# A change to a kernel

A Trainium2 kernel in raw Bass. Each change is traced through the code before it is run; then its result is given, and at the end why.

## The inputs

From the reference program:

~~~python
D_MODEL = 1024
BATCH = 1
SEQ = 256
DEPTH = 1
PLE_DIM = 256
D_POOL = 512
POOL_WINDOWS = (2, 4, 8, 16)
N_POOL_GROUPS = len(POOL_WINDOWS)
POOL_GROUP = D_POOL // N_POOL_GROUPS
D_ATTN = D_MODEL - D_POOL
N_HEADS = 8
HEAD_DIM = D_ATTN // N_HEADS
MOBA_BLOCK = 256
MOBA_TOPK = 3
Q_CHUNK = 32
NUM_BUCKETS = 32
MAX_DISTANCE = 128
D_FF = 2816
CONV_WIDTH = 3
EPS = 1e-6
D_IN = D_POOL + 3 * D_ATTN
DEPTH_2 = 2
CONV_WIDTH_2 = 512
CONV_K = 3
SWA_HEADS = 8
SWA_KV_HEADS = 2
SWA_HEAD_DIM = 64
WINDOW = 128
SWA_BLOCK = 128
GLA_HEADS = 4
GLA_DK = 64
GLA_DV = 128
GLA_GATE_RANK = 16
GLA_GATE_TAU = 16.0
GLA_CHUNK = 64
MLA_HEADS = 4
MLA_Q_RANK = 256
MLA_KV_RANK = 128
MLA_NOPE = 64
MLA_ROPE = 32
MLA_V = 128
MLA_BLOCK = 128
ROPE_THETA = 10000.0
D_FF_2 = ((-(-8 * D_MODEL // 3) + 255) // 256) * 256
ALPHA = (2.0 * DEPTH_2) ** 0.25
BETA = (8.0 * DEPTH_2) ** -0.25
LN_EPS = 1e-5
RMS_EPS = 1e-6
N_EVEN = (DEPTH_2 + 1) // 2
N_ODD = DEPTH_2 // 2
EVEN_IN = sum(EVEN_SPLITS)
def setup_inputs(seed=0):
    out = dict(first_inputs(seed))
    for name, value in second_inputs(seed + 1).items():
        if name != "x":
            out[name + "_2"] = value
    return out
def setup_inputs(seed=0):
    import zlib
    import numpy as np
    out = dict(_drawn_inputs(seed))
    spreads = {}
    factors = {'conv_b': 3.52,
     'ev_sinks_2': 8.0,
     'od_gla_w_gate_2': 3.902,
     'od_gla_b_gate_2': 8.0,
     'od_gla_norm_g_2': 8.0,
     'od_mla_q_norm_g_2': 8.0,
     'od_mla_kv_norm_g_2': 8.0}
    for name, (base, spread) in spreads.items():
        noise = np.random.default_rng([zlib.crc32(name.encode()), seed]).standard_normal(out[name].shape)
        drawn = base * np.exp(spread * noise) if base else spread * noise
        out[name] = __import__('jax').numpy.asarray(drawn.astype(out[name].dtype))
    for name, factor in factors.items():
        out[name] = (out[name] * factor).astype(out[name].dtype)
    return out
~~~

## The kernel

This version passes the check below. Parts that the changes do not touch are left out, as marked.

~~~python
from contextlib import ExitStack
import math
import numpy as np
import concourse.bass as bass
from concourse import mybir
F32 = mybir.dt.float32
F32R = mybir.dt.float32r
U8 = mybir.dt.uint8
ALU = mybir.AluOpType
ACT = mybir.ActivationFunctionType
AX_X = mybir.AxisListType.X
P = 128
SEQ = 256
D = 1024
NCH = D // P
PLE = 256
HEADS, DH = 8, 64
D_FF = 2816
NFF = D_FF // P
ALPHA = 4.0 ** 0.25
RMS_EPS, LN_EPS = 1e-6, 1e-5
BUCKETS, MAX_DISTANCE = 32, 128
GLA_H, GLA_CHUNK, GLA_TAU = 4, 64, 16.0
MLA_H, MLA_QK = 4, 96
NEG, LOWEST = -1e30, -3e38
UNIT = 1024
SLOTS = 6
# ... lines 28 to 58 left out
class Cursor:
    def __init__(self):
        self.n, self.turn, self.per = 0, None, 0
    def at(self, more=0):
        n = self.n + more
        return n if self.turn is None else self.turn * self.per + n
    def enter(self, turn, per):
        self.turn, self.per, self.start = turn, per, self.n
# ... lines 67 to 69 left out
class Chain:
    def __init__(self, eng, sem):
        self.eng, self.sem, self.count = eng, sem, Cursor()
    def done(self, ins):
        self.count.n += 1
        return ins.then_inc(self.sem, 1)
    def settle(self):
        self.eng.wait_ge(self.sem, self.count.at())
def build(nc, d, out):
    with ExitStack() as ctx:
        def sb(name, shape, dt=F32):
            return ctx.enter_context(nc.sbuf_tensor(name, shape, dt))
# ... lines 82 to 84 left out
        w_hi = sb("w_hi", [P, SLOTS, UNIT], F32R)
        w_lo = sb("w_lo", [P, SLOTS, UNIT], F32R)
        x_wide = sb("x", [P, NCH + NCH * SEQ])
        first_gain, x = x_wide[:, 0:NCH], x_wide[:, NCH:].rearrange("p (c t) -> p c t", c=NCH)
# ... lines 89 to 98 stand in the diff
        vtok = sb("vtok", [P, 2, 512])
        rinv = sb("rinv", [P, 512])
        tok_var = sb("tok_var", [P, 8])
# ... lines 102 to 108 left out
        bias = sb("bias", [P, HEADS, 384])
# ... lines 110 to 119 left out
        alpha_gain = sb("alpha_gain", [P, 8])
        alpha_shift = sb("alpha_shift", [P, 8])
# ... lines 122 to 142 left out
        h_fp, gate, conv, gate_n = (proj[:, i:i + 2, :] for i in (0, 2, 4, 6))
# ... lines 144 to 154 left out
        gained = sq[:, :, :].rearrange("p a b -> p (a b)").rearrange("p (t n) -> p t n", t=2)
        result = y[:, :, :].rearrange("p a b -> p (a b)").rearrange("p (t n) -> p t n", t=2)
        wide = bias[:, :, :].rearrange("p a b -> p (a b)")
# ... lines 158 to 164 left out
        names = """vec_loaded consts_loaded late_loaded pool_const table_ready table_copied table_stored bias_loaded
            pair_scored pair_read pair_shift pair_exp pair_scaled pair_turned pair_copied pair_summed v_turned
            head_loaded head_hi head_lo split_hi_done split_done units_done sq_ready sq_summed mean_done
            stat_done var_ready tok_rinv_ready spread_done x_chunk x_ready norm_hi operand_ready z_ready centred evac
            row_sq_ready row_var_ready last_loaded row_root_ready rows_dve rows_act rows_turned
            pooled pool_mixed mix_ready conv_done gate_act h_ready scaled
# ... lines 171 to 177 stand in the diff
        EV_IN, EV_EVEN, EV_ODD = 0, 14, 14 + 19
        x_loaded = [sem(f"x_loaded_{i}") for i in range(4)]
        STATISTICS = (2, 2, 2, 2, 4, 8, 2)
        x_mean_sb = x_sum[:, 1, :]
        def bank(b, a=0, n=512):
            return ps[:, b, a:a + n]
        def chunk(b, c):
            return ps[:, b, c * SEQ:c * SEQ + SEQ]
        def acc(c):
            return chunk(c // 2, c % 2)
        def pair(t, i):
# ... lines 189 to 194 stand in the diff
            return chunk(c // 2, c % 2) if c < 4 else chunk(2 + c % 4, 0)
        def odd_bank(c):
            return 4 + c if c < 2 else c % 4
        def bank2(b):
            return ps[:, b, :].rearrange("p (c t) -> p c t", c=2)
        def vcol(name, c, n=1):
            at = VEC[name] + c
            return vec[:, at:at + n]
        def fp(ap):
            return ap.bitcast(F32)
        def over(ap, n):
            return ap.unsqueeze(1).to_broadcast([ap.shape[0], n, ap.shape[1]])
# ... lines 207 to 217 left out
        def _(sp):
            sp.dma_start(x_wide[:, 0:NCH + 2 * SEQ], d["x_first"]).then_inc(x_loaded[0], 16)
            sp.dma_start(raw[:, 0, 0:512], d["stream"][0][:, 0:512]).then_inc(S["head_loaded"], 16)
            sp.dma_start(raw[:, 0, 512:], d["stream"][0][:, 512:]).then_inc(raw_loaded[0], 16)
            for i in range(1, 4):
                sp.dma_start(pair(x, i), d["x"][i - 1]).then_inc(x_loaded[i], 16)
# ... lines 224 to 230 left out
            with sp.Fori(1, rounds) as r:
                at = [sp.snap(r * SLOTS + s) for s in range(SLOTS)]
# ... lines 233 to 248 left out
        def _(pool):
            own = Chain(pool, S["x_own"])
            def chained(ins):
                own.done(ins)
                own.settle()
# ... lines 254 to 280 left out
            def chunk_passed(j):
                if j is not None:
                    pool.wait_ge(S["h_ready"], j)
            def sum_x(j=None):
                chunk_passed(j)
                chained(pool.tensor_tensor(x_sum[:], pair(x, 0), pair(x, 1), ALU.add))
                chained(pool.tensor_tensor(x_sum[:], x_sum[:], pair(x, 2), ALU.add))
                chunk_passed(j and j + 1)
                chained(pool.tensor_tensor(x_sum[:], x_sum[:], pair(x, 3), ALU.add))
                chained(pool.tensor_tensor(x_sum[:, 0, :], x_sum[:, 0, :], x_sum[:, 1, :], ALU.add))
                chained(pool.tensor_copy(sum_hi, x_sum[:, 0, :]))
                pool.tensor_tensor(sum_lo, x_sum[:, 0, :], fp(sum_hi), ALU.subtract).then_inc(S["x_summed"], 1)
            def centre_x(n):
                pool.wait_ge(S["x_mean_copied"], n)
# ... lines 295 to 310 stand in the diff
            norms = [0]
            row_roots(0)
            inverse_root(1)
            row_roots(1)
            pool.wait_ge(S["operand_ready"], 16)
# ... lines 316 to 322 stand in the diff
            norms[0] += 1
            inverse_root(4)
            pool.wait_ge(S["vop_lo"], 4)
            centre_x(3)
# ... lines 327 to 334 stand in the diff
        def _(pe):
            unit, sq_count, hidden, head_count = Cursor(), Cursor(), Cursor(), Cursor()
            def take():
                pe.wait_ge(S["split_done"], unit.at(1))
                return unit.n % SLOTS
            def given(last):
                last.then_inc(S["units_done"], 1)
                unit.n += 1
            def three(o, wh, wl, xh, xl, start, stop, **kw):
                pe.matmul(o, wh, xh, start=start, stop=False, **kw)
                pe.matmul(o, wh, xl, start=False, stop=False, **kw)
                return pe.matmul(o, wl, xh, start=False, stop=stop, **kw)
            def head_unit(i):
                def product(w, operand, c, k, start=False):
                    at = (2 * c + k) * P
# ... lines 350 to 373 left out
            def first_chunks(o, p, operand, hi=op_hi, lo=op_lo):
                outs = ((o, unit.n % SLOTS), (p, (unit.n + 1) % SLOTS))
                pe.wait_ge(S["split_done"], unit.at(2))
# ... lines 377 to 447 left out
            def row_part(ahead, xh, xl, t, last=False):
                pe.wait_ge(S["split_done"], unit.at(ahead + 1))
# ... lines 450 to 457 left out
                if last and t:
                    m.then_inc(S["units_done"], 2)
# ... lines 460 to 484 left out
            def mean_of_x(o):
                x_means[0] += 1
                x_sums[0] += 1
                pe.wait_ge(S["x_summed"], x_sums[0])
                pe.wait_ge(S["mean_rounded"], 1)
                pe.matmul(o, mean_r[:], sum_hi, start=True, stop=False)
                pe.matmul(o, mean_r[:], sum_lo, start=False, stop=True).then_inc(S["x_mean"], 1)
            x_means, x_sums = [0], [0]
            def mean_from_row(o):
                x_means[0] += 1
                pe.matmul(o, w_gate[:, 256:384], proj[0:33, 2, :], start=True, stop=True).then_inc(S["x_mean"], 1)
# ... lines 496 to 503 left out
            def square_mean(b, chunks=2):
                def src(c):
# ... lines 506 to 508 left out
                    return sq[:, c, :]
                token_means(b, [(0, 0, [lambda c=c: src(c) for c in (0, 1, 4)[:chunks]])])
            sums = [0]
            def spread(places):
                spreads[0] += 1
                pe.wait_ge(S["tok_rinv_ready"], spreads[0])
                for i, (col, b, at) in enumerate(places):
                    m = pe.transpose(bank(b, at, P), tok_rinv[:, col:col + 1].to_broadcast([P, P]), ident[:])
                m.then_inc(S["spread_done"], 1)
            spreads = [0]
            def add_residual():
                for c in range(NCH):
                    if c % 2 == 0:
                        pe.wait_ge(S["x_centred"], 12 + c // 2 + 1)
# ... lines 523 to 533 stand in the diff
                j, start, stat = hidden.n, 4 if shifted else 2, 0 if shifted else 4
                first_chunks(bank(start, 0, n), bank(start + 1, 0, n), operand, hi, lo)
                pe.wait_ge(S[free[0]], free[1])
                ahead = 1 if shifted else 0
                out_chunk(bank(6, 0, n), hi, lo, ks=range(ahead))
                square_mean(stat, 2 if shifted else 3)
                out_chunk(bank(6, 0, n), hi, lo, ks=range(ahead, ahead + 4))
                spread([(0, stat, SEQ), (1, stat, SEQ + P)])
                out_chunk(bank(6, 0, n), hi, lo, ks=range(ahead + 4, NCH))
                if not shifted:
                    pe.wait_ge(S["ple_evac"], 2)
                out_chunk(bank(7, 0, n), hi, lo)
                pe.wait_ge(S["rinv_copied"], scaled)
                down(0, j + 1, first=True)
# ... lines 548 to 570 stand in the diff
                    add_residual()
                    pe.wait_ge(S["h_ready"], j + NFF)
                    row_part(1, h_hi[:, 1, :], h_lo[:, 1, :], 0, last=True)
                    row_part(0, h_hi[:, 0, :], h_lo[:, 0, :], 1)
                    row_part(1, h_hi[:, 1, :], h_lo[:, 1, :], 1, last=True)
                else:
                    down(0, j + NFF - 1)
                    down(1, j + NFF, last=True)
                hidden.n += NFF
# ... lines 580 to 703 left out
            pe.wait_ge(S["x_mean_copied"], 1)
# ... lines 705 to 731 left out
            def span_pair(i):
# ... lines 733 to 737 left out
                for a in range(2):
                    for t in range(2):
                        at = 2 * i + (2 * t if i == 3 else 0)
                        both = spans[:, at:at + 2, :].rearrange("p l k -> p (l k)")
# ... lines 742 to 802 left out
            pe.wait_ge(S["vop_lo"], 4)
# ... lines 804 to 818 left out
            pe.wait_ge(S["x_mean_copied"], 3)
# ... lines 820 to 891 left out
            pe.wait_ge(S["x_mean_copied"], 3)
# ... lines 893 to 895 left out
        def _(act):
            own = Chain(act, S["act_step"])
            unit, split, head_count, hidden = (Cursor() for _ in range(4))
            def split_hi(between=None):
                s, turn = split.n % SLOTS, split.n // SLOTS
                act.wait_ge(raw_loaded[s], 16 * turn + 16 if split.turn is None else split.turn * 16 + (16 * turn + 16))
                if split.turn is not None or split.n >= SLOTS:
                    act.wait_ge(S["units_done"], split.at(1 - SLOTS))
# ... lines 904 to 914 left out
            def split_hi_by_half():
                act.wait_ge(S["head_loaded"], 16)
                act.activation(w_hi[:, 0, 0:512], raw[:, 0, 0:512], ACT.Copy).then_inc(S["head_hi"], 1)
                act.wait_ge(raw_loaded[0], 16)
                act.activation(w_hi[:, 0, 512:], raw[:, 0, 512:], ACT.Copy).then_inc(S["split_hi_done"], 1)
                split.n += 1
            def step(ahead=True, between=None):
                if ahead:
                    split_hi(between)
                unit.n += 1
            def unit_done():
                act.wait_ge(S["units_done"], unit.at())
# ... lines 927 to 933 left out
            def squares(i, src):
                act.activation(pair(sq, i), src, ACT.Square).then_inc(S["sq_ready"], 1)
# ... lines 936 to 944 left out
            def operand_piece(dst, src, ready, i):
                act.wait_ge(S[ready], seen[ready] + i + 1)
                act.activation(pair(dst, i), pair(src, i), ACT.Copy).then_inc(S["norm_hi"], 2)
            def operand_hi(src, gain=None):
                for c in range(NCH):
                    if gain is None:
                        act.wait_ge(S["x_chunk"], NCH + c + 1)
# ... lines 952 to 960 left out
            def normed_operand(gain, shift, layer):
                accs[0] += 3
                act.wait_ge(S["units_done"], unit.at(-2))
                act.activation(op_hi_wide[:, :, SEQ:], vcol(shift, layer * 8, 8).unsqueeze(2).to_broadcast([P, NCH, 2]),
                               ACT.Copy).then_inc(S["shift_hi"], 1)
# ... lines 966 to 974 left out
            def copy_mean(n, b=6):
                act.wait_ge(S["x_mean"], n)
                act.activation(x_mean_sb, chunk(b, 0), ACT.Copy).then_inc(S["x_mean_copied"], 1)
            def copy_out(dst, src, func=ACT.Copy, scale=1.0):
                act.activation(dst, src, func, scale=scale).then_inc(S["evac"], 1)
            def pair_exp(g, sink):
# ... lines 981 to 984 left out
                for b, cols in enumerate((slice(0, P), slice(P, 384))):
                    for e in range(2):
                        i = 2 * b + e
                        m = act.activation(pair_logit[:, r, e, cols], pair_logit[:, r, e, cols], ACT.Exp,
                                           bias=pair_stat[:, r, i:i + 1], accum_out=pair_stat[:, r, 4 + i:5 + i])
# ... lines 990 to 995 left out
            def pair_attention(g, values_ready, sink=False):
# ... lines 997 to 1010 left out
                    pair_copy(g + 2)
                step()
                step()
# ... lines 1014 to 1058 stand in the diff
                act.wait_ge(x_loaded[i], 16)
                for c in (2 * i, 2 * i + 1):
                    act.activation(op_hi[:, c, :], x[:, c, :], ACT.Copy, scale=first_gain[:, c:c + 1]
                                   ).then_inc(S["norm_hi"], 1)
# ... lines 1063 to 1066 left out
            for i in range(4):
                squares(i, pair(x, i))
            for c in range(16):
# ... lines 1070 to 1073 left out
                if c == 12:
# ... lines 1075 to 1077 left out
                    act.activation(p_hi[:], pt[:], ACT.Copy).then_inc(S["p_hi_done"], 1)
                    act.activation(mean_r[:], mean_w[:, 0, :], ACT.Copy).then_inc(S["mean_rounded"], 1)
            v_units = unit.n
            def moba_values_ready():
                act.wait_ge(S["units_done"], v_units)
# ... lines 1083 to 1100 left out
            for c in range(NCH):
                step()
                unit_done()
                act.activation(sq[:, c, :], chunk(gate_bank(c), 0), ACT.Sigmoid).then_inc(S["sig_done"], 1)
# ... lines 1105 to 1108 left out
            for c in range(18):
                step()
                unit_done()
                copy_out(proj[:, c, :] if c < 16 else (swa_k, swa_v)[c - 16], chunk(c % 4, 0),
                         scale=DH ** -0.5 if 12 <= c < 16 else 1.0)
                if c == 9:
                    copy_mean(1)
            def swa_values_ready():
                act.wait_ge(S["v_turned"], 1)
# ... lines 1118 to 1124 stand in the diff
                if i > 2:
                    act.wait_ge(S["faded"], i - 2)
                at = (i + 1) % 2 * P
                src = ps[:, 6:8, :].rearrange("p a (t k) -> p a t k", t=2)[:, :, :, at:at + P]
                act.activation(gee[:, i % 2, :].rearrange("p (a t k) -> p a t k", a=2, t=2), src, ACT.Exp,
                               scale=1.0 / GLA_TAU).then_inc(S["fade"], 1)
            def normed_x(i):
                act.wait_ge(S["x_scaled"], i + 1)
                for k in (2 * i, 2 * i + 1):
                    act.activation(x[:, k, :], sq[:, k, :], ACT.Identity, bias=vcol("ln_ffn_b", k),
                                   scale=vcol("ln_ffn_g", k)).then_inc(S["x_normed"], 1)
            def load_exp():
                act.activation(first[:], minus_half[:, 0:1], ACT.Exp)
            for c in range(10):
# ... lines 1139 to 1141 left out
                if c == 3:
# ... lines 1143 to 1147 left out
                    act.activation(soft, soft, ACT.Ln, bias=1.0).then_inc(S["softplus_done"], 1)
# ... lines 1149 to 1162 left out
                if c == 7:
                    for i in range(4):
                        act.wait_ge(S["x_normed"], 8 + 2 * i + 2)
                        act.activation(pair(mix_hi, i), pair(x, i), ACT.Copy).then_inc(S["vop_hi"], 1)
                if c == 8:
                    act.wait_ge(S["evac"], EV_ODD + 8)
                    own.done(act.activation(sq[:, 4:6, :], proj[:, 0:2, :], ACT.Square))
                    act.activation(sq[:, 6, :], proj[:, 3, :], ACT.Square).then_inc(S["mla_sq"], 1)
# ... lines 1171 to 1185 left out
            for b in range(2):
                m = act.activation(mq[0:64, 2 * b:2 * b + 2, :], ps[0:64, b, :].rearrange("p (c t) -> p c t", c=2), ACT.Copy,
                                   scale=MLA_QK ** -0.5)
# ... lines 1189 to 1194 left out
            for a in range(2):
                act.activation(pair(sq, a), bank2(2 + a), ACT.Square).then_inc(S["gla_sq"], 1)
# ... lines 1197 to 1199 left out
            for i in range(2):
                step()
                unit_done()
                act.activation(proj[:, 10 + i, :], chunk(7 - i, 0), ACT.Silu).then_inc(S["gr_done"], 1)
# ... lines 1204 to 1218 left out
            act.wait_ge(S["pair_summed"], 9)
            act.activation(mix_hi[:, 4:6, :], ps[:, 4:6, 0:SEQ], ACT.Copy).then_inc(S["mla_mix_hi"], 1)
            pair_copy(9)
# ... lines 1222 to 1228 stand in the diff
                               accum_out=row_sq[:, b:b + 1]).then_inc(S["row_sq_ready"], 1)
            assert unit.n == UNITS and split.n == UNITS, (unit.n, split.n)
        @block.vector
        def _(dve):
            own = Chain(dve, S["dve_step"])
            unit, split, stats, hidden, head_count, ln = (Cursor() for _ in range(6))
            hi_n, means = [0], [0]
            def split_lo():
                s = split.n % SLOTS
                dve.wait_ge(S["split_hi_done"], split.at(1))
                if centred(split.n):
                    m = dve.scalar_tensor_tensor(w_lo[:, s, :], raw[:, s, :], row_mean[:, s:s + 1], fp(w_hi[:, s, :]),
                                                 ALU.add, ALU.subtract)
                else:
                    m = dve.tensor_tensor(w_lo[:, s, :], raw[:, s, :], fp(w_hi[:, s, :]), ALU.subtract)
                m.then_inc(S["split_done"], 1)
                split.n += 1
            def split_lo_left():
                s = split.n % SLOTS
                dve.wait_ge(S["split_hi_done"], split.at(1))
# ... lines 1249 to 1262 left out
            def step(ahead=True):
                if ahead:
                    split_lo()
                unit.n += 1
            def unit_done():
                dve.wait_ge(S["units_done"], unit.at())
            def chained(ins):
                own.done(ins)
                own.settle()
# ... lines 1272 to 1292 left out
            def hand_statistic(b, eps):
# ... lines 1294 to 1298 left out
                dve.tensor_scalar(tok_var[:, 0:n], bank(b, 0, n), eps, None, ALU.add).then_inc(S["var_ready"], 1)
# ... lines 1300 to 1308 left out
            def post_norm(n, gain, eps, operand=None):
                def variance(t):
                    dve.wait_ge(S["row_sq_ready"], 4 * n + 2 * t + 2)
                    dve.tensor_scalar(row_var[:, t:t + 1], row_sq[:, 2 * t:2 * t + 1], row_sq[:, 2 * t + 1:2 * t + 2],
                                      eps(t), ALU.add, ALU.add).then_inc(S["row_var_ready"], 1)
# ... lines 1314 to 1344 left out
            def last_layer_norm(n):
                def piece(v, t, f):
                    return v[:, t, f * 512:f * 512 + 512]
                def variance(t):
                    dve.wait_ge(S["row_sq_ready"], 4 * n + 2 * t + 2)
                    dve.tensor_scalar(row_var[:, t:t + 1], row_sq[:, 2 * t:2 * t + 1], row_sq[:, 2 * t + 1:2 * t + 2],
                                      LN_EPS, ALU.add, ALU.add).then_inc(S["row_var_ready"], 1)
                def gain(t, f):
# ... lines 1353 to 1373 left out
            def layer_norm(gain, shift, layer, between=None):
                k = ln.n
                ln.n += 1
                dve.wait_ge(S["shift_hi"], k + 1)
# ... lines 1378 to 1382 left out
                dve.wait_ge(S["x_centred"], 4 * k + 4)
# ... lines 1384 to 1394 left out
            def put_mix(c, n, src, to_hi=mix_hi, to_lo=mix_lo):
                hi, lo = to_hi[:, c:c + n, :], to_lo[:, c:c + n, :]
                chained(dve.tensor_copy(hi, src))
                dve.tensor_tensor(lo, src, fp(hi), ALU.subtract).then_inc(S["mix_ready"], n)
            def sinks_of(g):
                at = VEC["sinks"] + g % 4
# ... lines 1401 to 1439 left out
            def pair_mix(g, turned):
# ... lines 1441 to 1445 left out
                dve.tensor_tensor(lo, src, fp(hi), ALU.subtract).then_inc(S["mix_ready"], 1)
# ... lines 1447 to 1470 left out
            def copy_rinv(b):
                rinvs[0] += 1
                dve.wait_ge(S["spread_done"], stats.n)
                dve.tensor_copy(rinv[:, 0:SEQ], chunk(b, 1)).then_inc(S["rinv_copied"], 1)
                dve.wait_ge(S["rinv_copied"], rinvs[0])
            rinvs = [0]
# ... lines 1477 to 1488 stand in the diff
                        eps = RMS_EPS if convolve else LN_EPS
                        hand_statistic(4 if convolve else 0, eps)
                        dve.wait_ge(S["tok_rinv_ready"], stats.n)
                        step()
                        copy_rinv(4 if convolve else 0)
                    for part in range(2):
                        if begins:
                            if part:
# ... lines 1497 to 1503 stand in the diff
                                chained(dve.tensor_tensor(g, chunk(up, 0), rinv[:, 0:SEQ], ALU.mult))
                                chained(dve.tensor_scalar(conv[:, c, :], g, wcol(2 * NFF, j), wcol(3 * NFF, j),
                                                          ALU.mult, ALU.add))
                                chained(dve.scalar_tensor_tensor(conv[:, c, 1:], g[:, 0:SEQ - 1], wcol(NFF, j),
                                                                 conv[:, c, 1:], ALU.mult, ALU.add))
                                dve.scalar_tensor_tensor(conv[:, c, 2:], g[:, 0:SEQ - 2], wcol(0, j), conv[:, c, 2:],
                                                         ALU.mult, ALU.add).then_inc(S["conv_done"], 1)
                            else:
                                own.done(dve.tensor_tensor(g, chunk(up, 0), rinv[:, 0:SEQ], ALU.mult))
                                dve.tensor_copy(shift_col[:, c:c + 1], bank(4 + 2 * c, SEQ, 1)
                                                ).then_inc(S["conv_done"], 1)
                    unit_done()
# ... lines 1516 to 1521 stand in the diff
                        chained(dve.scalar_tensor_tensor(h_fp[:, c, :], conv[:, c, :], bank(5 + 2 * c, SEQ, 1),
                                                         gate[:, c, :], ALU.add, ALU.mult))
                    chained(dve.tensor_copy(h_hi[:, c, :], h_fp[:, c, :]))
                    dve.tensor_tensor(h_lo[:, c, :], h_fp[:, c, :], fp(h_hi[:, c, :]), ALU.subtract
                                      ).then_inc(S["h_ready"], 1)
                    if begins:
                        split_lo()
                        if convolve:
# ... lines 1530 to 1556 stand in the diff
            for i in range(4):
                if i == 0:
                    split_lo_by_half()
# ... lines 1560 to 1563 left out
                for c in (2 * i, 2 * i + 1):
                    m = dve.scalar_tensor_tensor(op_lo[:, c, :], x[:, c, :], first_gain[:, c:c + 1], fp(op_hi[:, c, :]),
                                                 ALU.mult, ALU.subtract)
# ... lines 1567 to 1577 left out
            for c in range(16):
# ... lines 1579 to 1618 left out
                if c == 14:
                    dve.wait_ge(S["pool_mixed"], 1)
                    for g in range(4):
                        src = chunk(g // 2, g % 2)
                        chained(dve.tensor_scalar(mix_hi[:, g, :], src, vcol("pool_scale", g), None, ALU.mult))
                        dve.scalar_tensor_tensor(mix_lo[:, g, :], src, vcol("pool_scale", g), fp(mix_hi[:, g, :]),
                                                 ALU.mult, ALU.subtract).then_inc(S["mix_ready"], 1)
# ... lines 1626 to 1704 left out
            def scaled_x(i):
                dve.tensor_tensor(pair(sq, i), pair(y, i), over(rinv[:, 0:SEQ], 2), ALU.mult).then_inc(S["x_scaled"], 1)
            for c in range(10):
# ... lines 1708 to 1728 left out
                if c == 4:
                    dve.wait_ge(S["softplus_done"], 1)
                    dve.scalar_tensor_tensor(log_gate, bank(7), 0.0, soft, ALU.min, ALU.subtract).then_inc(S["gate_summed"], 1)
                    scaled_x(2)
                    dve.wait_ge(S["gate_hi"], 1)
                    dve.tensor_tensor(log_lo, log_gate, fp(log_hi), ALU.subtract).then_inc(S["gate_split"], 1)
# ... lines 1735 to 1741 left out
                if c == 7:
                    for i in range(4):
                        dve.wait_ge(S["vop_hi"], i + 1)
                        dve.tensor_tensor(pair(mix_lo, i), pair(x, i), fp(pair(mix_hi, i)), ALU.subtract
                                          ).then_inc(S["vop_lo"], 1)
# ... lines 1747 to 1758 left out
            dve.tensor_copy(rinv[:], bank(0)).then_inc(S["rinv_ready"], 1)
# ... lines 1760 to 1776 left out
            turned, scale = sq[lo_q, 4:8, :], MLA_QK ** -0.5
# ... lines 1778 to 1786 left out
            dve.tensor_tensor(mq[lo_q, :, :], mq[lo_q, :, :], turned, ALU.add).then_inc(S["rope_done"], 1)
# ... lines 1788 to 1813 left out
            dve.tensor_tensor(mix_lo[:, 4:6, :], ps[:, 4:6, 0:SEQ], fp(mix_hi[:, 4:6, :]), ALU.subtract
# ... lines 1815 to 1818 left out
            dve.wait_ge(S["pair_summed"], 10)
            put_mix(6, 2, ps[:, 4:6, 0:SEQ])
            step()
# ... lines 1822 to 1828 stand in the diff
    k, n = w.shape
    t = w.reshape(k // P, P, n // P, P)
    if per_chunk == "out":
# ... lines 1832 to 1835 left out
def token_units(w):
    k, n = w.shape
    per = UNIT // n
    return w.reshape(k // P // per, per, P, n).transpose(0, 2, 1, 3).reshape(-1, P, UNIT)
def feed_forward_units(w_gate, w_up, w_down):
    g, u, dn = units_of(w_gate, "out"), units_of(w_up, "out"), units_of(w_down, "in")
    order = [g[0], u[0], g[1], u[1]]
    for j in range(2, NFF):
        order += [dn[j - 2], g[j], u[j]]
    return np.stack(order + [dn[NFF - 2], dn[NFF - 1]])
def stream_of(i):
# ... lines 1847 to 1861 left out
    mean = np.full((D, 1), 1.0 / D, np.float32)
# ... lines 1863 to 1919 left out
def arrays_of(i):
# ... lines 1921 to 1931 left out
    gate = np.concatenate([i["od_gla_w_gate_2"][0], np.zeros((16, 256), np.float32), i["od_gla_b_gate_2"]], 0)
# ... lines 1933 to 1948 left out
~~~

## The check

Each version is built for the chip and then run in the instruction-level simulator with its race detector on. The run must end, and the outputs must be finite and agree with the reference within bounds. A version can fail by a data race, a semaphore race, a deadlock, NaN or inf, wrong values, a read of memory that it has not written, or a refusal by the build. The simulator fills memory that was never written with NaN and refuses most reads of bytes that still belong to an earlier tile.

## Change 1, to the kernel above

~~~diff
--- before.py
+++ after.py
@@ -89,10 +89,10 @@
         op_hi_wide = sb("op_hi", [P, NCH, SEQ + 2], F32R)
         op_lo_wide = sb("op_lo", [P, NCH, SEQ + 2], F32R)
         op_hi, op_lo = op_hi_wide[:, :, 0:SEQ], op_lo_wide[:, :, 0:SEQ]
-        mix_hi = sb("mix_hi", [P, NCH, SEQ], F32R)
-        mix_lo = sb("mix_lo", [P, NCH, SEQ], F32R)
-        p_hi = sb("p_hi", [P, 2, SEQ], F32R)
-        p_lo = sb("p_lo", [P, 2, SEQ], F32R)
+        mix = sb("mix", [P, 2, NCH, SEQ], F32R)
+        mix_hi, mix_lo = mix[:, 0], mix[:, 1]
+        p_both = sb("p_both", [P, 2, 2, SEQ], F32R)
+        p_hi, p_lo = p_both[:, 0], p_both[:, 1]
         y = sb("y", [P, NCH, SEQ])
         sq = sb("sq", [P, NCH, SEQ])
         proj = sb("proj", [P, 16, SEQ])
@@ -171,7 +171,7 @@
             mean_rounded p_hi_done p_split ple_done ple_evac sig_done gate_z softplus_done gate_summed gate_hi gate_split spans_rounded span_done fade faded faded_cleared
             level_done level_kept v_copied gla_out gla_sq gla_copied gla_normed gr_done
             mla_sq mla_normed rinv_ready mla_hi mla_split rope_done mla_evac mla_mix_hi
-            shift_hi x_own x_scaled x_normed x_summed x_mean x_mean_copied x_centred vop_hi vop_lo
+            shift_hi x_own x_scaled x_normed normed_hi normed_lo alpha_made x_summed x_mean x_mean_copied x_centred vop_hi vop_lo
             act_step dve_step result_ready acc_done rinv_copied out_stored""".split()
         S = {n: sem(n) for n in names}
         raw_loaded = [sem(f"raw_loaded_{s}") for s in range(SLOTS)]
@@ -189,6 +189,9 @@
             return t[:, 2 * i:2 * i + 2, :]
         def turned_apart(c):
             return chunk(4 + c // 2, c % 2) if c < 6 else chunk(1, c % 2)
+        def normed(c, n=1):
+            both = mix[:, :, 2 + c:2 + c + n, :] if c < 6 else p_both[:, :, c - 6:c - 6 + n, :]
+            return both if n > 1 else both[:, :, 0, :]
         def gate_bank(c):
             return (4, 5, 2, 3, 0, 1, 2, 3)[c]
         def in_out(c):
@@ -295,16 +298,7 @@
                 for i in range(4):
                     pool.tensor_tensor(pair(x, i), pair(x, i), over(x_mean_sb, 2), ALU.subtract
                                        ).then_inc(S["x_centred"], 1)
-            def normed_x(gain, shift, scaled, j):
-                pool.wait_ge(S["rinv_copied"], scaled)
-                for i in range(4):
-                    chunk_passed(j + 2 + i)
-                    own.done(pool.tensor_tensor(pair(sq, i), pair(y, i), over(rinv[:, 0:SEQ], 2), ALU.mult))
-                own.settle()
-                for c in range(NCH):
-                    chunk_passed(j + 6 + c)
-                    pool.tensor_scalar(x[:, c, :], sq[:, c, :], gain[:, c:c + 1], shift[:, c:c + 1], ALU.mult, ALU.add
-                                       ).then_inc(S["x_normed"], 1)
+            def sum_normed_x(j):
                 norms[0] += 1
                 pool.wait_ge(S["x_normed"], 8 * norms[0])
                 sum_x(j + 14)
@@ -316,7 +310,7 @@
             sum_x()
             centre_x(1)
             inverse_root(2)
-            normed_x(vcol("ln_mix_g", 0, 8), vcol("ln_mix_b", 0, 8), 2, NFF)
+            sum_normed_x(NFF)
             centre_x(2)
             pool.memset(faded[0], 0.0).then_inc(S["faded_cleared"], 1)
             inverse_root(3)
@@ -327,8 +321,9 @@
             inverse_root(5)
             inverse_root(6)
             own.done(pool.tensor_scalar(alpha_gain[:], vcol("ln_mix_g", 8, 8), ALPHA, None, ALU.mult))
-            chained(pool.tensor_scalar(alpha_shift[:], vcol("ln_mix_b", 8, 8), ALPHA, None, ALU.mult))
-            normed_x(alpha_gain, alpha_shift, 4, 2 * NFF)
+            own.settle()
+            pool.tensor_scalar(alpha_shift[:], vcol("ln_mix_b", 8, 8), ALPHA, None, ALU.mult).then_inc(S["alpha_made"], 1)
+            sum_normed_x(2 * NFF)
             centre_x(4)
             row_roots(2)
         @block.tensor
@@ -523,11 +518,20 @@
                     for t in range(2):
                         pe.matmul(ps[:, 2 * t + c // 4, c % 4 * P:c % 4 * P + P], x[:, c, t * P:t * P + P], ident[:],
                                   start=False, stop=False, is_transpose=True, skip_group_check=True)
+            norms = [0]
             def feed_forward(operand, free, scaled, shifted=True, final=False):
                 hi, lo, n = (op_hi_wide, op_lo_wide, SEQ + 2) if shifted else (op_hi, op_lo, SEQ)
                 def up(c):
                     out_chunk(bank(4 + 2 * c, 0, n), hi, lo)
                     out_chunk(bank(5 + 2 * c, 0, n), hi, lo)
+                def up_normed(c):
+                    for b in (4 + 2 * c, 5 + 2 * c):
+                        s = take()
+                        for k in range(NCH):
+                            w, x_both = slice(k * P, k * P + P), normed(k)
+                            m = three(bank(b, 0, SEQ), w_hi[:, s, w], w_lo[:, s, w], x_both[:, 0, :], x_both[:, 1, :],
+                                      k == 0, k == NCH - 1)
+                        given(m)
                 def down(c, j, first=False, last=False):
                     pe.wait_ge(S["h_ready"], j)
                     (in_chunk if shifted and not final else row_chunk)(h_hi[:, c, :], h_lo[:, c, :], first, last)
@@ -548,23 +552,35 @@
                 up(0)
                 down(1, j + 2)
                 up(1)
-                turns = NFF // 2 - 3
+                later = up
+                if shifted:
+                    down(0, j + 3)
+                    up(0)
+                    down(1, j + 4)
+                    up(1)
+                    norms[0] += 1
+                    later = up_normed
+                done = 2 if shifted else 0
+                turns = (NFF - done) // 2 - 3
                 with pe.Fori(0, turns) as i:
                     unit.enter(i, 6)
-                    down(0, i * 2 + (j + 3))
-                    up(0)
-                    down(1, i * 2 + (j + 4))
-                    up(1)
+                    down(0, i * 2 + (j + 3 + done))
+                    if shifted:
+                        pe.wait_ge(S["normed_hi"], NCH * norms[0])
+                        pe.wait_ge(S["normed_lo"], 4 * norms[0])
+                    later(0)
+                    down(1, i * 2 + (j + 4 + done))
+                    later(1)
                     unit.leave(turns)
                 down(0, j + NFF - 3)
-                up(0)
+                later(0)
                 if shifted:
                     pe.wait_ge(S["h_ready"], j + NFF - 2)
                     mean_of_x(chunk(6, 0))
                 down(1, j + NFF - 2)
                 if shifted:
                     pe.wait_ge(S["x_mean_copied"], x_means[0])
-                up(1)
+                later(1)
                 if final:
                     pe.wait_ge(S["h_ready"], j + NFF - 1)
                     row_part(0, h_hi[:, 0, :], h_lo[:, 0, :], 0)
@@ -1014,45 +1030,64 @@
                 pair_copy(g + 3)
                 step()
                 step()
-            def feed_forward(convolve, late=0, mean=0):
+            def normed_pair(i, gain, shift, own_gain, own_shift):
+                act.wait_ge(S["x_scaled"], 4 * normed_n[0] + i + 1)
+                for c in (2 * i, 2 * i + 1):
+                    act.activation(normed(c)[:, 0, :], sq[:, c, :], ACT.Identity, bias=shift[:, c:c + 1],
+                                   scale=gain[:, c:c + 1]).then_inc(S["normed_hi"], 1)
+                    act.activation(x[:, c, :], sq[:, c, :], ACT.Identity, bias=own_shift[:, c:c + 1],
+                                   scale=own_gain[:, c:c + 1]).then_inc(S["x_normed"], 1)
+            normed_n = [0]
+            def feed_forward(convolve, late=0, mean=0, norm=None):
                 j0 = hidden.n
-                def hidden_chunk(c, j):
+                def hidden_chunk(c, j, whole=False):
                     for part in range(2):
                         step(ahead=not (late and isinstance(j, int) and j == NFF - 1))
-                    act.wait_ge(S["conv_done"], j + (j0 + 1))
+                    if whole:
+                        act.wait_ge(S["units_done"], unit.at(-1))
+                    else:
+                        act.wait_ge(S["conv_done"], j + (convs[0] + 1))
                     if convolve:
                         m = act.activation(gate[:, c, :], conv[:, c, :], ACT.Gelu_apprx_tanh)
+                    elif whole:
+                        m = act.activation(gate[:, c, :], bank(4 + 2 * c, 0, SEQ), ACT.Silu)
                     else:
                         m = act.activation(gate[:, c, :], gate_n[:, c, :], ACT.Silu, bias=shift_col[:, c:c + 1])
                     m.then_inc(S["gate_act"], 1)
+                    if norm and isinstance(j, int) and 2 <= j < 6:
+                        normed_pair(j - 2, *norm)
                 hidden_chunk(0, 0)
                 hidden_chunk(1, 1)
-                step()
-                hidden_chunk(0, 2)
-                step()
-                hidden_chunk(1, 3)
-                turns = NFF // 2 - 3
+                for j in range(2, 4 if convolve else 6):
+                    step()
+                    hidden_chunk(j % 2, j)
+                done = 0 if convolve else 2
+                turns = (NFF - done) // 2 - 3
+                if norm:
+                    normed_n[0] += 1
                 per = sum(centred(split.n + i) for i in range(6))
                 with act.Fori(0, turns) as i:
                     unit.enter(i, 6)
                     split.enter(i, 6)
                     own.count.enter(i, per)
                     step()
-                    hidden_chunk(0, i * 2 + 4)
+                    hidden_chunk(0, i * 2 + (4 + done), whole=not convolve)
                     step()
-                    hidden_chunk(1, i * 2 + 5)
+                    hidden_chunk(1, i * 2 + (5 + done), whole=not convolve)
                     unit.leave(turns)
                     split.leave(turns)
                     own.count.leave(turns)
                 step()
-                hidden_chunk(0, NFF - 2)
+                hidden_chunk(0, NFF - 2, whole=not convolve)
                 if mean:
                     copy_mean(mean)
                 step()
-                hidden_chunk(1, NFF - 1)
+                hidden_chunk(1, NFF - 1, whole=not convolve)
                 step(ahead=not late)
                 step(ahead=not late)
                 hidden.n = j0 + NFF
+                convs[0] += NFF if convolve else 6
+            convs = [0]
             act.wait_ge(S["pool_const"], 1)
             own.done(act.activation(first[:], mean_w[:, 0, 0:1], ACT.Copy))
             for i in range(4):
@@ -1118,7 +1153,8 @@
                 copy_out(vtok[:, :, 0:P], bank(6, 0, SEQ).rearrange("p (t n) -> p t n", t=2))
             pair_attention(4, swa_values_ready, sink=True)
             normed_operand("ln_mix_g", "ln_mix_b", 0)
-            feed_forward(False, mean=2)
+            layer_gain, layer_shift = vcol("ln_mix_g", 0, 8), vcol("ln_mix_b", 0, 8)
+            feed_forward(False, mean=2, norm=(layer_gain, layer_shift, layer_gain, layer_shift))
             normed_operand("ln_ffn_g", "ln_ffn_b", 0)
             def fade(i):
                 act.wait_ge(S["span_done"], (i + 1) // 2)
@@ -1222,7 +1258,9 @@
             for _ in range(5):
                 step()
             normed_operand("ln_mix_g", "ln_mix_b", 1)
-            feed_forward(False, late=2, mean=4)
+            act.wait_ge(S["alpha_made"], 1)
+            feed_forward(False, late=2, mean=4,
+                         norm=(vcol("ln_mix_g", 8, 8), vcol("ln_mix_b", 8, 8), alpha_gain, alpha_shift))
             for b in range(4):
                 acc_complete(b)
                 act.activation(wide[:, b * 512:b * 512 + 512], bank(b), ACT.Square, scale=D ** -0.5,
@@ -1477,12 +1515,25 @@
             def split_p():
                 dve.wait_ge(S["p_hi_done"], 1)
                 dve.tensor_tensor(p_lo[:], pt[:], fp(p_hi[:]), ALU.subtract).then_inc(S["p_split"], 1)
-            def feed_forward(convolve, late=0, deferred=False):
+            def scaled_pair(i):
+                dve.tensor_tensor(pair(sq, i), pair(y, i), over(rinv[:, 0:SEQ], 2), ALU.mult).then_inc(S["x_scaled"], 1)
+            def normed_lo_pair(i, scaled_by):
+                dve.wait_ge(S["x_normed"], (NCH * 2 if scaled_by else 0) + 2 * i + 2)
+                dve.wait_ge(S["normed_hi"], NCH * normed_n[0] + 2 * i + 2)
+                both = normed(2 * i, 2)
+                if scaled_by:
+                    m = dve.scalar_tensor_tensor(both[:, 1], pair(x, i), 1.0 / scaled_by, fp(both[:, 0]),
+                                                 ALU.mult, ALU.subtract)
+                else:
+                    m = dve.tensor_tensor(both[:, 1], pair(x, i), fp(both[:, 0]), ALU.subtract)
+                m.then_inc(S["normed_lo"], 1)
+            normed_n = [0]
+            def feed_forward(convolve, late=0, deferred=False, scaled_by=None):
                 j0 = hidden.n
                 def wcol(at, j):
                     return vec[:, bass.ds(j + (VEC["conv_w"] + at), 1)] if not isinstance(j, int) else \
                         vec[:, j + VEC["conv_w"] + at:j + VEC["conv_w"] + at + 1]
-                def hidden_chunk(c, j):
+                def hidden_chunk(c, j, whole=False):
                     begins = isinstance(j, int) and j == 0
                     up = 2 if begins and convolve else 4 + 2 * c
                     if begins:
@@ -1497,7 +1548,7 @@
                                 step(ahead=False)
                         else:
                             step(ahead=not (late and isinstance(j, int) and j == NFF - 1))
-                        if part == 0:
+                        if part == 0 and not whole:
                             unit_done()
                             g = gate_n[:, c, :]
                             if convolve:
@@ -1516,6 +1567,9 @@
                     if convolve:
                         dve.wait_ge(S["gate_act"], j + (j0 + 1))
                         chained(dve.tensor_tensor(h_fp[:, c, :], gate[:, c, :], chunk(up + 1, 0), ALU.mult))
+                    elif whole:
+                        dve.wait_ge(S["gate_act"], j + (j0 + 1))
+                        chained(dve.tensor_tensor(h_fp[:, c, :], gate[:, c, :], chunk(up + 1, 0), ALU.mult))
                     else:
                         chained(dve.tensor_tensor(conv[:, c, :], chunk(up + 1, 0), rinv[:, 0:SEQ], ALU.mult))
                         dve.wait_ge(S["gate_act"], j + (j0 + 1))
@@ -1530,27 +1584,33 @@
                             dve.wait_ge(S["var_ready"], stats.n)
                             own.done(dve.tensor_scalar(tok_ffn[:], tok_var[:, 0:2], eps, None, ALU.mult))
                 hidden_chunk(0, 0)
-                hidden_chunk(1, 1)
-                step()
-                hidden_chunk(0, 2)
-                step()
-                hidden_chunk(1, 3)
-                turns, per = NFF // 2 - 3, 8 + 2 * convolve
+                for j in range(1, 4 if convolve else 6):
+                    if j > 1:
+                        step()
+                    hidden_chunk(j % 2, j)
+                    if not convolve and j < 5:
+                        scaled_pair(j - 1)
+                    if not convolve and j > 1:
+                        normed_lo_pair(j - 2, scaled_by)
+                done = 0 if convolve else 2
+                if not convolve:
+                    normed_n[0] += 1
+                turns, per = (NFF - done) // 2 - 3, 10 if convolve else 4
                 with dve.Fori(0, turns) as i:
                     unit.enter(i, 6)
                     split.enter(i, 6)
                     own.count.enter(i, per)
                     step()
-                    hidden_chunk(0, i * 2 + 4)
+                    hidden_chunk(0, i * 2 + (4 + done), whole=not convolve)
                     step()
-                    hidden_chunk(1, i * 2 + 5)
+                    hidden_chunk(1, i * 2 + (5 + done), whole=not convolve)
                     unit.leave(turns)
                     split.leave(turns)
                     own.count.leave(turns)
                 step()
-                hidden_chunk(0, NFF - 2)
-                step()
-                hidden_chunk(1, NFF - 1)
+                hidden_chunk(0, NFF - 2, whole=not convolve)
+                step()
+                hidden_chunk(1, NFF - 1, whole=not convolve)
                 step(ahead=not late and not deferred)
                 step(ahead=not late and not deferred)
                 hidden.n = j0 + NFF
@@ -1822,7 +1882,7 @@
             step()
             step()
             layer_norm("ln_mix_g", "ln_mix_b", 1)
-            feed_forward(False, late=2)
+            feed_forward(False, late=2, scaled_by=ALPHA)
             last_layer_norm(2)
             assert unit.n == UNITS and split.n == UNITS, (unit.n, split.n)
 def units_of(w, per_chunk):
~~~

### Trace

1. The hunks in order.
 - `mix` joins `mix_hi`/`mix_lo` and `p_both` joins `p_hi`/`p_lo`, with the same bytes.
 - New semaphores are `normed_hi`, `normed_lo` and `alpha_made`.
 - `normed(c, n)` maps chunks 0..5 to `mix[:, :, 2:8]` and 6..7 to `p_both`.
 - Pool loses `normed_x` and keeps `sum_normed_x`. `alpha_shift` now increments `alpha_made`.
 - PE peels hidden chunks 4 and 5. Its loop has 7 turns and uses `up_normed` on banks 4..7.
 - Act gains `normed_pair`, writing `normed(c)` hi and `x`, and a `whole` path. `conv_done` is counted through `convs`.
 - Act waits on `alpha_made` before the last feed-forward.
 - DVE gains `scaled_pair` (increments `x_scaled`), `normed_lo_pair`, a `whole` path and `per = 4`.

2. Shapes of the views. `normed(7)` is `p_both[:, :, 1:2, :][:, :, 0, :]`, which is [P,2,256], and `x_both[:, 0, :]` is [P,256]. `normed(6, 2)[:, 1]` is `p_both[:, 1, 0:2]`, which is [P,2,256] like `pair(x, 3)`. The matmul takes SBUF inputs and writes 256 fp32 columns, inside one bank. The placement of `h_hi`/`h_lo` is left out, so their overlap with `mix[:, :, 2:8]` cannot be tested.

3. PE chunk count for a shifted call, j = `hidden.n`. Chunks 0 and 1 come from the head, then 2 and 3. The peeled part does `down(0, j + 3)`, chunk 4, `down(1, j + 4)`, chunk 5. Turn 0 does `down(0, j + 5)`, chunk 6, `down(1, j + 6)`, chunk 7. Turn 3 makes chunks 12 and 13, and turn 6 makes 18 and 19 after `down(0, j + 17)` and `down(1, j + 18)`. The tail starts with `down(0, j + 19)` and makes 20 and 21. Act peels `range(2, 6)` and DVE `range(1, 6)`; both loop over `i * 2 + 6` and end at 20 and 21. All three agree at 6 units a turn.

4. Is DVE's `per = 4` right? A whole chunk has two chained instructions, `h_fp` and `h_hi`; the `g` and `conv` ones are gone. Two chunks give 4. The convolved chunk has 3 + 2, giving 10 for two. This closes.

5. Are `conv_done` values right? DVE increments it 22 times in the convolved call and 6 in each other call. Act uses `j + (convs[0] + 1)` with bases 0, 22 and 28. At j = 2 of the last call it waits for 31, which chunk 2 gives. This closes.

6. Does the whole path lose an order? Act waits `unit.at(-1)`, the gate unit of this chunk, then reads bank 4+2c while PE writes bank 5+2c, so the banks differ. Before that gate unit, PE passed `pe.wait_ge(S["h_ready"], j)` in `down(c, ...)` for the previous chunk of the same c. DVE's read of `gate[:, c]` precedes that `h_ready`. DVE reads bank 5+2c after its `unit_done()`. It overwrites `h_hi` after the up unit, which PE runs after the older `down`. Nothing is lost.

7. Is there a cycle through `normed_lo_pair`? DVE finishes chunk i+2, then waits for `normed_hi` at 2i+2. Act's `normed_pair(i)` follows its chunk i+2 and needs `conv_done` of that chunk and `scaled_pair(i)`, issued after chunk i+1. Both are earlier on DVE. PE asks for `normed_lo` at 4 times its count only in the loop, after chunk 5. The counts are 8 and 4 in the first call, 16 and 8 in the second. No cycle.

8. Is `alpha_made` a cycle? Act waits before its last feed-forward, and Pool reaches the line after `inverse_root(6)`, which needs the statistic made during that call. PE's `first_chunks` and the first part of unit 3 need splits that Act runs several units ahead. The printed code shows no demand on Act's later work; the lines of the statistic are partly left out. `alpha_gain` is settled before `alpha_shift`, so one increment covers both.

9. Values. A whole chunk multiplies W by `gain * sq + shift` with sq = y * rinv, equal to the old sum of scaled product and shift column. In the last call `x` holds ALPHA times that, and `1.0 / scaled_by` undoes it before hi is subtracted. Right to rounding.

10. Now each wait on `x_scaled`. Before the change only `scaled_x(i)` in the ten-unit loop incremented it, and Act's `normed_x(i)` has `act.wait_ge(S["x_scaled"], i + 1)`. After the change, `scaled_pair` increments it 4 times in the feed-forward that precedes that loop: i = 0 after chunk 1, up to i = 3 after chunk 4. At the loop's entry it is already 4. `normed_x(0)` waits for 1 and `normed_x(3)` for 4, all met. The values needed are 5 to 8. The line is printed and no hunk alters it.

11. What does that wait protect? DVE's `scaled_x(i)` writes `pair(sq, i)` and Act's `normed_x(i)` reads `sq[:, k, :]`, then overwrites `x`. Does another wait order them? `scaled_x(2)` follows the increment of `gate_summed`, so a wait on `gate_summed` does not cover it. It precedes `gate_split`, which may reach Act through `span_done`, but the calls of `fade` are left out. Act's `split_hi` waits on `units_done`, and those units' lo halves were split by DVE units earlier, so they do not show that DVE has reached `scaled_x`. The call sites of `normed_x` and of `scaled_x(0)`, `(1)`, `(3)` are left out. The printed lines offer no replacement order for i = 2 or 3.

12. The same miscount occurs in the last call. `normed_pair` waits `4 * 1 + i + 1`, 5 to 8, while the count on entry is already 8; 9 to 12 is needed. Is that a race too? Act has just waited `conv_done` of chunk i+2, which DVE increments after issuing `scaled_pair(i)`. The Trainium skill's page on TensorE gives VectorE a strict FIFO queue, and the kernel already relies on that increment to cover the earlier write of `g`. So this one is covered by order on DVE, and only the middle `normed_x` is exposed.

13. Are the `x_normed` counts shifted as well? Old Pool gave 8, the middle 8; now Act gives the same. The wait `8 + 2 * i + 2` and base `NCH * 2` still hold. Pool's `8 * norms[0]` gives 8 and 24. This closes.

14. Weighing. Loops, counts, banks and values close. The one defect in printed lines is `act.wait_ge(S["x_scaled"], i + 1)`, which four new earlier increments have emptied, leaving Act's read of `sq` unordered with DVE's write. Only unseen waits between the hidden call sites could save it. The forecast is a data race on `sq` in the first loop after the layer's feed-forward, with some room for a pass.

Verdict before the run: it fails with a data race (chance of passing: 32 in 100).

### Result

The version failed with a data race.

~~~text
RaceCondition: Single-core race (core 0)
WRITE(sq) without proper synchronization with prior op READ(sq) which is Activation instruction #458, but this WRITE is only synchronized with Activation instructions through #452.
Prior Instruction I-5723 : ACT Activation wait:S[x_scaled]>=1 out=[dt.float32@x_set+8:[[2056, 128], [1, 256]]] in=[dt.float32@sq_set:[[2048, 128], [1, 256]], dt.float32@vec_set+176:[[204, 128], [1, 1]], dt.float32@vec_set+160:[[204, 128], [1, 1]], 0] func=ActivationFunctionType.Identity  update:S[x_normed]++1
Current Instruction I-7196 : DVE TensorTensor out=[dt.float32@sq_set:[[2048, 128], [1, 512]]] in=[dt.float32@y_set:[[2048, 128], [1, 512]], dt.float32@rinv_set:[[512, 128], [0, 2], [1, 256]]] op=AluOpType.mult  update:S[x_scaled]++1
~~~

## Trying a fix

Steps 10 and 11 found it: Activation #458, I-5723, is `normed_x(0)` passing `x_scaled` >= 1, and I-7196 is likely `scaled_x(0)`, writing that `sq` later. The thresholds must count all earlier increments. Step 12's wait in `normed_pair` gets the same mend.

~~~diff
--- before.py
+++ after.py
@@ -1032,5 +1032,5 @@
                 step()
             def normed_pair(i, gain, shift, own_gain, own_shift):
-                act.wait_ge(S["x_scaled"], 4 * normed_n[0] + i + 1)
+                act.wait_ge(S["x_scaled"], 8 * normed_n[0] + i + 1)
                 for c in (2 * i, 2 * i + 1):
                     act.activation(normed(c)[:, 0, :], sq[:, c, :], ACT.Identity, bias=shift[:, c:c + 1],
@@ -1166,5 +1166,5 @@
                                scale=1.0 / GLA_TAU).then_inc(S["fade"], 1)
             def normed_x(i):
-                act.wait_ge(S["x_scaled"], i + 1)
+                act.wait_ge(S["x_scaled"], 4 + i + 1)
                 for k in (2 * i, 2 * i + 1):
                     act.activation(x[:, k, :], sq[:, k, :], ACT.Identity, bias=vcol("ln_ffn_b", k),
~~~

DVE raises `x_scaled` to 4, then 8, then 12. Act now asks for 1 to 4, 5 to 8 and 9 to 12, so each read of `sq` follows its own write. Each `scaled_pair(i)` is issued before DVE needs Act's matching `normed_hi`, so no cycle appears. The remaining risk is a later fault that this race hid, in the last feed-forward: `alpha_made`, or the reuse of `mix` and `p_both`. A pass is likelier than not. Chance of passing: 77 in 100.

The patched version passed the check.

The run confirms that counting all twelve increments removes the race, and it reports no fault behind it; the patched version was not run on a chip. The patch cures the fault and gives up no part of the change. The hunk in `normed_pair` was not tested alone, and step 12 found that read already covered by order on DVE. Naming `scaled_x(0)` is a reading, since its call is left out.

## Why change 1 failed

The rule comes from the code and the message: a wait is a threshold, and earlier increments for other writes, here from `scaled_pair` on the same engine, can meet it too soon. Before the change only `scaled_x` raised `x_scaled`, so `i + 1` in `normed_x` meant that the matching write of `sq` had finished. A chip could be harmed too: the engines run independently, and Act can normalise old `sq` contents into `x`. The size of the error was not measured.

The trace in hindsight. Step 10 decided it, with four earlier increments against waits for 1 to 4; step 11 asked what else could order `sq`. The recounts of steps 3, 4, 5 and 13 hold. Step 11 rested on left-out call sites and argued for i = 2 or 3; the message shows i = 0 unprotected. Steps 2 and 8 left the place of `h_hi` and the `alpha_made` cycle partly open; the run of the patched version, with those lines unchanged, reports no fault in either.

To carry over. When a change adds increments to an existing counting semaphore, from the same engine or another, recount every older wait on it, unedited ones included: a fixed threshold such as `i + 1` may be met before the write it guards.
